# A change to a kernel

A Trainium2 kernel in Tile. Each change is traced through the code before it is run; then its result is given, and at the end why.

## The inputs

From the reference program:

~~~python
D_MODEL = 1024
BATCH = 1
SEQ = 512
DEPTH = 1
F32 = jnp.float32
EPS = 1e-6
MEM_LEN = 256
GRID_W = 64
CONV_W = 3
ML_HEADS = 4
ML_HEAD_DIM = 128
ML_WIDTH = ML_HEADS * ML_HEAD_DIM
ML_CHUNK = 64
NA_HEADS = 8
NA_HEAD_DIM = 64
NA_WIDTH = NA_HEADS * NA_HEAD_DIM
NA_WIN_ROWS_MAX = 8
NA_WIN_COLS = 16
XA_HEADS = 4
XA_HEAD_DIM = 128
XA_WIDTH = XA_HEADS * XA_HEAD_DIM
N_BRANCHES = 3
D_FF = 2816
IN_SPLITS = (ML_WIDTH, ML_WIDTH, ML_WIDTH, ML_WIDTH, 4 * ML_HEADS, 3 * NA_WIDTH, XA_WIDTH, N_BRANCHES * D_MODEL)
IN_WIDTH = sum(IN_SPLITS)
NEG_INIT = -1e30
kernel_name = "hybrid_mlstm_natten_memxattn_block"
_drawn_inputs = setup_inputs
def setup_inputs(seed: int = 0) -> dict:
    key = jax.random.key(seed)
    ks = jax.random.split(key, 24)
    def dense(k, shape, fan_in):
        return jax.random.normal(k, shape, F32) * (fan_in ** -0.5)
    def gain(k, shape):
        return 1.0 + 0.05 * jax.random.normal(k, shape, F32)
    def small(k, shape, scale):
        return scale * jax.random.normal(k, shape, F32)
    L = DEPTH
    return {
        "x": jax.random.normal(ks[0], (BATCH, SEQ, D_MODEL), F32),
        "mem": jax.random.normal(ks[1], (BATCH, MEM_LEN, D_MODEL), F32),
        "mix_norm_g": gain(ks[2], (L, D_MODEL)),
        "w_in": dense(ks[3], (L, D_MODEL, IN_WIDTH), D_MODEL),
        "b_ml_igate": small(ks[4], (L, 2, ML_HEADS), 0.1),
        "b_ml_fgate": jnp.linspace(3.0, 6.0, ML_HEADS, dtype=F32) + small(ks[5], (L, 2, ML_HEADS), 0.1),
        "w_ml_conv": dense(ks[6], (L, CONV_W, 2 * ML_WIDTH), CONV_W),
        "b_ml_conv": small(ks[7], (L, 2 * ML_WIDTH), 0.02),
        "ml_norm_g": gain(ks[8], (L, ML_WIDTH)),
        "na_rpb": small(ks[9], (L, NA_HEADS, 2 * NA_WIN_ROWS_MAX - 1, 2 * NA_WIN_COLS - 1), 0.1),
        "mem_norm_g": gain(ks[10], (L, D_MODEL)),
        "w_mem_kv": dense(ks[11], (L, D_MODEL, 2 * XA_WIDTH), D_MODEL),
        "b_merge_gate": small(ks[12], (L, N_BRANCHES * D_MODEL), 0.02),
        "w_br_ml": dense(ks[13], (L, ML_WIDTH, D_MODEL), ML_WIDTH),
        "w_br_na": dense(ks[14], (L, NA_WIDTH, D_MODEL), NA_WIDTH),
        "w_br_xa": dense(ks[15], (L, XA_WIDTH, D_MODEL), XA_WIDTH),
        "w_out": dense(ks[16], (L, D_MODEL, D_MODEL), D_MODEL),
        "ffn_norm_g": gain(ks[17], (L, D_MODEL)),
        "w_ffn_up": dense(ks[18], (L, D_MODEL, 2 * D_FF), D_MODEL),
        "w_ffn_conv": dense(ks[19], (L, CONV_W, D_FF), CONV_W),
        "b_ffn_conv": small(ks[20], (L, D_FF), 0.02),
        "w_ffn_down": dense(ks[21], (L, D_FF, D_MODEL), D_FF),
        "final_norm_g": gain(ks[22], (D_MODEL,)),
    }
def setup_inputs(seed=0):
    import zlib
    import numpy as np
    out = dict(_drawn_inputs(seed))
    spreads = {}
    factors = {'b_ml_igate': 36.913,
     'b_ml_conv': 8.0,
     'ml_norm_g': 14.486,
     'na_rpb': 26.037,
     'mem_norm_g': 8.0,
     'b_merge_gate': 8.0,
     'b_ffn_conv': 16.286,
     'ffn_norm_g': 4.592}
    for name, (base, spread) in spreads.items():
        noise = np.random.default_rng([zlib.crc32(name.encode()), seed]).standard_normal(out[name].shape)
        drawn = base * np.exp(spread * noise) if base else spread * noise
        out[name] = __import__('jax').numpy.asarray(drawn.astype(out[name].dtype))
    for name, factor in factors.items():
        out[name] = (out[name] * factor).astype(out[name].dtype)
    return out
~~~

## The kernel

This version passes the check below. Parts that the changes do not touch are left out, as marked.

~~~python
import math
from contextlib import ExitStack
import numpy as np
import concourse.bass as bass
import concourse.tile as tile
from concourse import mybir
from concourse.masks import make_identity
from concourse._compat import with_exitstack
F32 = mybir.dt.float32
F32R = mybir.dt.float32r
AF = mybir.ActivationFunctionType
ALU = mybir.AluOpType
AX = mybir.AxisListType
P = 128
S = 512
D = 1024
KT = D // P
NT = S // P
M = 256
# ... lines 20 to 33 stand in the diff
XSC = 128.0 ** -0.5
GK = math.sqrt(2.0 / math.pi) * 0.044715
GC = 1.0 / 0.044715
VEC = {}
_o = 0
for _n, _w in (("mix_g", 8), ("ffn_g", 8), ("mem_g", 8), ("fin_g", 8), ("mlw", 24), ("mlb", 8),
               ("mgb", 24), ("ffw", 66), ("ffb", 22), ("mlng", 4)):
    VEC[_n] = _o
    _o += _w
NVEC = _o
def block_list():
    L = []
    for i in range(4):
        L.append((("mlq", i), 1024))
    for f in range(4):
        L.append((("mlk", f), 1024))
    for c in range(4):
        n = 272 if c == 0 else 256
        for h in range(2):
            L.append((("tm", c, h), 4 * n))
    for n in ("xaq", "o", "memk", "memv", "naq", "nak"):
        for f in range(4):
            L.append(((n, f), 1024))
    for br in range(3):
        for fp in range(4):
            L.append((("g", br, 2 * fp), 1024))
            L.append((("g", br, 2 * fp + 1), 1024))
            L.append((("br", br, fp), 1024))
    for f in range(8):
        L.append((("out", f), 1024))
    for hh in range(2):
        for f in range(HF * hh, HF * (hh + 1)):
            L.append((("ua", f), 1024))
            L.append((("uu", f), 1024))
        for f in range(8):
            for i, n in ((0, 8), (1, 3)):
                L.append((("dn", hh, f, i), n * 128))
    return L
BLOCKS = block_list()
BINDEX = {}
_off = 0
for _i, (_k, _n) in enumerate(BLOCKS):
    BINDEX[_k] = (_i, _off, _n)
    _off += P * _n
WTOTAL = _off
BCOLS = {n: (lambda k: P) for n in ("mlk", "o", "xaq", "memk", "naq", "nak", "g", "out", "ua", "uu", "dn")}
BCOLS.update({n: (lambda k: 512) for n in ("mlq", "memv")})
BCOLS["tm"] = lambda k: 272 if k[1] == 0 else 256
BCOLS["br"] = lambda k: 256
@with_exitstack
def hybrid_block(ctx, tc, xT, memT, wflat, vecs, gbias, nabias, outa, outb):
    nc = tc.nc
# ... lines 86 to 92 stand in the diff
    atp = ctx.enter_context(tc.tile_pool(name="atp", bufs=4, space=bass.MemoryType.PSUM))
    dp = ctx.enter_context(tc.tile_pool(name="dp", bufs=1, space=bass.MemoryType.DRAM))
    uid = [0]
# ... lines 96 to 103 stand in the diff
        return tp.tile([P, 32], F32, tag="tiny", name=nm("y"), bufs=12)[:, :n]
    def mmps():
        return mmp.tile([P, 512], F32, tag="mm", name=nm("mm"))
    def atps():
        return atp.tile([P, 512], F32, tag="at", name=nm("at"))
    raws, split = {}, {}
    RAW_AHEAD, SPLIT_AHEAD = 3, 1
    st = {"raw": 0, "split": 0}
    def emit_raw(i):
        key, n = BLOCKS[i]
        _, off, _ = BINDEX[key]
        r = wp.tile([P, BW], F32, tag="raw", name=nm("wr"), bufs=3)
        src = wflat[off:off + P * n].rearrange("(p n) -> p n", p=P)
        if i == 0:
            for a, b in ((0, P), (P, n // 2), (n // 2, n)):
                SY.dma_start(r[:, a:b], src[:, a:b])
        else:
            SY.dma_start(r[:, :n], src)
# ... lines 122 to 127 left out
    def emit_split(i):
        key, n = BLOCKS[i]
        r = raws.pop(i)
        c, hs = halves(i)
        split[i] = []
        for a, b in hs:
            h = wp.tile([P, HWD], F32R, tag="hi", name=nm("wh"), bufs=4)
            l = wp.tile([P, HWD], F32R, tag="lo", name=nm("wl"), bufs=4)
            m = (b - a) * c
            for u, v in ((0, P), (P, m)) if i == 0 and a == 0 else ((0, m),):
                src = r[:, a * c + u:a * c + v]
                A.activation(h[:, u:v], src, AF.Copy)
                V.tensor_tensor(l[:, u:v], src, h[:, u:v].bitcast(F32), op=ALU.subtract)
            for k in range(a, b):
                q = slice((k - a) * c, (k - a + 1) * c)
                split[i].append((h[:, q], l[:, q]))
    def weights(key):
        i, _, n = BINDEX[key]
# ... lines 146 to 152 left out
    def mm3(ps, lh, ll, rh, rl, start, stop):
        PE.matmul(ps, lh, rh, start=start, stop=False)
        PE.matmul(ps, lh, rl, start=False, stop=False)
        PE.matmul(ps, ll, rh, start=False, stop=stop)
    def split_act(h, l, src, scale=1.0):
        A.activation(h, src, AF.Copy, scale=scale)
        V.scalar_tensor_tensor(l, src, scale, h.bitcast(F32), op0=ALU.mult, op1=ALU.subtract)
# ... lines 160 to 165 left out
    def load_x(k):
        if k < KT:
            t = scr()
            SY.dma_start(t, xT[:, k, :])
            xk.append(t)
    load_x(0)
    SY.dma_start(vec, vecs)
# ... lines 173 to 177 left out
    G.dma_start(gb, gbias.partition_broadcast(P))
# ... lines 179 to 181 left out
    G.memset(ones, 1.0)
    nhalf = cp.tile([P, 16], F32, name="nhalf")
    G.memset(nhalf, -0.5)
    tri, msk = [], []
    for d in range(2):
        sgn = 1 if d == 0 else -1
        t = cp.tile([P, P], F32, name=f"tri{d}")
        G.affine_select(out=t, in_=ones, compare_op=ALU.is_ge, fill=0.0, base=0,
                        pattern=[[sgn, P]], channel_multiplier=-sgn)
        tri.append(t)
        m = cp.tile([P, P], F32, name=f"msk{d}")
        G.memset(m, 0.0)
        G.affine_select(out=m, in_=m, compare_op=ALU.is_ge, fill=NEG, base=0,
                        pattern=[[sgn, P]], channel_multiplier=-sgn)
        msk.append(m)
    pads = []
    for i in range(2):
        t = cp.tile([P, 514], F32, name=f"pad{i}")
        G.memset(t[:, 0:1], 0.0)
        G.memset(t[:, 513:514], 0.0)
        pads.append(t)
    mgbh = cp.tile([P, 24], F32, name="mgbh")
    V.tensor_scalar(mgbh, vec[:, VEC["mgb"]:VEC["mgb"] + 24], 0.5, None, op0=ALU.mult)
    ngh = cp.tile([P, 4], F32, name="ngh")
    V.tensor_scalar(ngh, vec[:, VEC["mlng"]:VEC["mlng"] + 4], 0.5, None, op0=ALU.mult)
    def rstd_cols(acc, ntok, tag, n=D):
        nt = ntok // P
        ps = atps()
        for t in range(nt):
            PE.matmul(ps[:, t:t + 1], acc[:, t * P:(t + 1) * P], ones[:, 0:1], start=True, stop=True)
        v = tiny(nt)
        V.tensor_scalar(v, ps[:, :nt], 1.0 / n, EPS, op0=ALU.mult, op1=ALU.add)
        col = cp.tile([P, nt], F32, name=f"rc_{tag}")
        G.tensor_tensor(col, v, nhalf[:, :nt], op=ALU.pow)
        return col
    def rstd_row(col, ntok, tag):
        dg = scr(ntok)
        for t in range(ntok // P):
            V.tensor_scalar(dg[:, t * P:(t + 1) * P], ident, col[:, t:t + 1], None, op0=ALU.mult)
        pb = atps()
        PE.matmul(pb[:, :ntok], ones, dg, start=True, stop=True)
# ... lines 223 to 231 stand in the diff
        split_act(XH[k], XL[k], xk[k], vcol("mix_g", k))
        if k == 0:
            A.activation(acc, xk[k], AF.Square)
        else:
            sq = scr()
            A.activation(sq, xk[k], AF.Square)
            G.tensor_tensor(acc, acc, sq, op=ALU.add)
        load_x(k + 4)
    x_part(0)
    done = 1
    for k in range(KT):
        if k % 2 == 0:
            ws = weights(("mlq", k // 2))
        while done < min(KT, k + 1 + (k > 2)):
            x_part(done)
            done += 1
        if k == KT - 2:
            rc = rstd_cols(acc, S, "x")
        wh, wl = ws[k % 2]
        for f in range(4):
            fs = slice(f * P, (f + 1) * P)
            mm3(ps_q[f], wh[:, fs], wl[:, fs], XH[k], XL[k], k == 0, k == KT - 1)
            if k == KT - 1 and f == 0:
                rb = rstd_row(rc, S, "x")
    rcc = cp.tile([P, NT], F32, name="rcc")
    V.tensor_scalar(rcc, rc, C_ML, None, op0=ALU.mult)
    npad = [0]
    def conv(ps, rbt, w, b, i, n):
        pad = pads[npad[0] % 2]
        npad[0] += 1
        V.tensor_tensor(pad[:, 1:513], ps, rbt, op=ALU.mult)
        t1 = scr()
        A.activation(t1, pad[:, 0:512], AF.Identity, scale=vcol(w, i), bias=vcol(b, i))
# ... lines 265 to 291 stand in the diff
            t = scr()
# ... lines 293 to 309 stand in the diff
        if c == 3:
            mem_part()
        n = 272 if c == 0 else 256
        pss = [(mmps if c % 2 else atps)() for _ in range(NT)]
        for h in range(2):
            ws = weights(("tm", c, h))
            for t in range(NT):
                tsl = slice(t * P, (t + 1) * P)
                for k in range(4):
                    kk = 4 * h + k
                    ps = pss[t][:, :n]
                    mm3(ps, XH[kk][:, tsl], XL[kk][:, tsl], ws[k][0], ws[k][1], kk == 0, kk == KT - 1)
        for t in range(NT):
            ps = pss[t]
            if c == 0:
# ... lines 325 to 331 stand in the diff
    for t in range(NT):
# ... lines 333 to 349 stand in the diff
        T4 = lambda a: a.rearrange("p (t d h) -> p t d h", t=4, d=2)
        f = tiny(32)
        V.tensor_copy(T4(f), gv[:, :, :, 1, :])
        af = tiny(32)
        V.scalar_tensor_tensor(af, f, -1.0, f, op0=ALU.mult, op1=ALU.max)
        e = tiny(32)
        A.activation(e, af, AF.Exp, scale=-1.0)
        r = tiny(32)
        V.tensor_scalar(r, e, 2.0, None, op0=ALU.add)
        V.reciprocal(r, r)
        z = tiny(32)
        V.tensor_tensor(z, e, r, op=ALU.mult)
        z2 = tiny(32)
        V.tensor_tensor(z2, z, z, op=ALU.mult)
        p = tiny(32)
        V.tensor_scalar(p, z2, 1.0 / 15.0, None, op0=ALU.mult)
        for c in (13, 11, 9, 7, 5, 3):
            V.scalar_tensor_tensor(p, p, 1.0 / c, z2, op0=ALU.add, op1=ALU.mult)
        V.scalar_tensor_tensor(p, p, 1.0, z, op0=ALU.add, op1=ALU.mult)
        mn = tiny(32)
        V.tensor_scalar(mn, f, 0.0, None, op0=ALU.min)
        lf = cp.tile([P, 32], F32, name="lf")
        V.scalar_tensor_tensor(lf, p, -2.0, mn, op0=ALU.mult, op1=ALU.add)
        yield
        lfc = cp.tile([P, NT, 100], F32, name="lfc")
        G.memset(lfc, 0.0)
        for d in range(2):
            G.tensor_copy(lfc[:, :, 32 * d:32 * d + 4], T4(lf)[:, :, d, :])
            G.tensor_copy(lfc[:, :, 64 + 32 * d:68 + 32 * d], gv[:, :, d, 0, :])
        pl = atps()
        for t in range(NT):
            PE.matmul(pl[:100, t * P:(t + 1) * P], lfc[:, t, :], ident, start=True, stop=True)
        lr = scr()
        A.activation(lr[:36], pl[:36, :], AF.Copy)
        mr = scr()
        G.memset(mr[:64], 0.0)
        V.tensor_tensor_scan(mr[0:4, :], lr[0:4, :], pl[64:68, :], NEG, op0=ALU.add, op1=ALU.max)
        V.tensor_tensor_scan(mr[32:36, ::-1], lr[32:36, ::-1], pl[96:100, ::-1], NEG, op0=ALU.add, op1=ALU.max)
        yield
        pa = [atps(), atps()]
        for d in range(2):
            for t in range(NT):
                PE.matmul(pa[d][:36, t * P:(t + 1) * P], lfc[:, t, :36], tri[d], start=True, stop=True)
        rr = scr()
        rd = dp.tile([2, 4, S], F32, name="rd")
        for d in range(2):
            q = slice(32 * d, 32 * d + 4)
            V.tensor_tensor(rr[q, :], pa[d][q, :], mr[q, :], op=ALU.subtract)
            G.dma_start(rd[d], rr[q, :])
        yield
        pm = atps()
        for t in range(NT):
            PE.matmul(pm[:, t * 36:(t + 1) * 36], mr[:36, t * P:(t + 1) * P], ident[:36, :36], start=True, stop=True)
        em = cp.tile([P, NT, 36], F32, name="em")
        A.activation(em.rearrange("p t c -> p (t c)"), pm[:, :NT * 36], AF.Exp, scale=-1.0)
        pc = atps()
        pcv = pc[:, 0:32].rearrange("p (t d h) -> p t d h", t=4, d=2)
        for d in range(2):
            PE.matmul(pc[:, 16 * d:16 * d + 16], tri[d], T4(lf)[:, :, d, :], start=True, stop=True)
        PE.matmul(pc[:, 32:64], ones, lf, start=True, stop=True)
# ... lines 410 to 412 left out
        for d in range(2):
            V.tensor_tensor(bi[:, d, 0], gv[:, :, d, 0, :], pc[:, 16 * d:16 * d + 16].rearrange("p (t h) -> p t h", t=4),
                            op=ALU.subtract)
            for k in range(1, 4):
                if d == 0:
                    V.tensor_tensor(bi[:, 0, k, 0:4 - k], bi[:, 0, k - 1, 0:4 - k], tot[:, k - 1:3, 0, :], op=ALU.add)
                else:
                    V.tensor_tensor(bi[:, 1, k, k:4], bi[:, 1, k - 1, k:4], tot[:, 1:5 - k, 1, :], op=ALU.add)
        ml.update(rd=rd, em=em, bi=bi)
        yield
    def ml_all():
        yield from ml_prep()
        rd, em, bi = ml["rd"], ml["em"], ml["bi"]
# ... lines 426 to 463 stand in the diff
            V.tensor_tensor(den, den, emv[:, 0:9:8, h], op=ALU.max)
            V.reciprocal(den, den)
            A.activation(H[:, js], pv[:, 0, 0:128], AF.Copy, scale=den[:, 0:1])
            V.scalar_tensor_tensor(H[:, js], pv[:, 1, 0:128], den[:, 1:2], H[:, js], op0=ALU.mult, op1=ALU.add)
            sq = scr(128)
            A.activation(sq, H[:, js], AF.Square, accum_out=ss[:, J:J + 1])
        def normalise(H, ss):
            v = tiny(4)
            V.tensor_scalar(v, ss, 1.0 / 128.0, EPS, op0=ALU.mult, op1=ALU.add)
            rs = tiny(4)
            G.tensor_tensor(rs, v, nhalf[:, :4], op=ALU.pow)
            for J in range(NT):
                js = slice(J * P, (J + 1) * P)
                V.tensor_scalar(H[:, js], H[:, js], rs[:, J:J + 1], None, op0=ALU.mult)
        def emit_y(h, H):
            pt = atps()
            for J in range(NT):
# ... lines 481 to 496 stand in the diff
            if prev:
                values_J(h - 1, 3, E, *prev)
                normalise(*prev)
# ... lines 500 to 506 stand in the diff
            for J in range(1, NT):
                E2 = weights_J(h, J, R, rm, kq)
                if J == 3 and h < 3:
                    R, rm = load_R(h + 1)
                values_J(h, J - 1, E, H, ss)
                E = E2
                if J == 1 and prev:
                    emit_y(h - 1, prev[0])
                yield
            prev = (H, ss)
        values_J(3, 3, E, *prev)
        normalise(*prev)
# ... lines 519 to 534 stand in the diff
                V.tensor_tensor(k2[oth], kn[own], k2[own].bitcast(F32), op=ALU.subtract)
                V.tensor_tensor(QL[own], qn[own], q2[own].bitcast(F32), op=ALU.subtract)
                QS.append(q2)
# ... lines 538 to 544 stand in the diff
            QS, KS, QL = ops
            e, bp = (i // 2) % 2, i % 2
            es = slice(64 * e, 64 * e + 64)
            ps = atps()
            sm = scr()
            mx = tiny(2)
            for j in range(2):
                b = 2 * bp + j
                bs = slice(b * P, (b + 1) * P)
                ks = KS[e][:, :, CW[b]:CW[b] + 32]
                PE.matmul(ps[:, j * M:(j + 1) * M], QS[e][:, bs], ks, start=True, stop=False)
                PE.matmul(ps[:, j * M:(j + 1) * M], QL[es, bs], ks[es], start=False, stop=True)
            V.tensor_tensor(sm, ps, bt, op=ALU.add)
            smv = sm.rearrange("p (a b) -> p a b", a=2)
            V.tensor_reduce(mx, smv, axis=AX.X, op=ALU.max, negate=True)
            su = tiny(2)
            for j in range(2):
                A.activation(smv[:, j, :], smv[:, j, :], AF.Exp, bias=mx[:, j:j + 1], accum_out=su[:, j:j + 1])
# ... lines 563 to 566 left out
        def transposes(i, sm):
            pt = atps()
            for j in range(4):
                PE.transpose(pt[:, j * P:(j + 1) * P], sm[:, j * P:(j + 1) * P], ident)
            ptS = scr()
            if i % 2 == 0:
                A.activation(ptS, pt, AF.Copy)
            else:
                V.tensor_copy(ptS, pt)
            return ptS
        def values(i, ptS, py):
            h, e, bp = i // 2, (i // 2) % 2, i % 2
            es = slice(64 * e, 64 * e + 64)
            for j in range(4):
# ... lines 581 to 590 stand in the diff
        ops = prep(0)
        bt = bias_tile(0)
        sms, pts, py = {}, {}, None
        yield
        for t in range(n + 2):
            if t < n:
                nb = bias_tile(t + 1) if t + 1 < n else None
                sms[t] = scores(t, ops, bt)
                bt = nb
                if t % 4 == 3 and t + 1 < n:
                    ops = prep((t + 1) // 4)
            i = t - 2
            if 0 <= i:
                if i % 4 == 0:
                    py = atps().rearrange("p (b q) -> p b q", b=4)
                values(i, pts.pop(i), py)
                if i % 4 == 3:
                    store(i // 4, py)
            i = t - 1
# ... lines 610 to 628 stand in the diff
            for i in range(2):
                t = 2 * tq + i
                tsl = slice(t * P, (t + 1) * P)
                mm3(ps[:, i * M:(i + 1) * M], q[0][:, tsl], q[1][:, tsl], k[0], k[1], True, True)
            mx = tiny(2)
            psv = ps.rearrange("p (a b) -> p a b", a=2)
            V.tensor_reduce(mx, psv, axis=AX.X, op=ALU.max, negate=True)
            V.tensor_scalar(mx, mx, XSC, None, op0=ALU.mult)
            sm = scr()
            su = tiny(2)
            for i in range(2):
                A.activation(sm[:, i * M:(i + 1) * M], psv[:, i, :], AF.Exp, scale=XSC, bias=mx[:, i:i + 1],
                             accum_out=su[:, i:i + 1])
            V.reciprocal(su, su)
            for i in range(2):
                V.tensor_scalar(sm[:, i * M:(i + 1) * M], sm[:, i * M:(i + 1) * M], su[:, i:i + 1], None, op0=ALU.mult)
            return sm
        def transposes(tq, sm, pT):
            pt = atps()
            for i in range(2):
                for hf in range(2):
                    PE.transpose(pt[:, (2 * hf + i) * P:(2 * hf + i + 1) * P],
                                 sm[:, i * M + hf * P:i * M + (hf + 1) * P], ident)
            for hf in range(2):
                ms = slice(tq * M, (tq + 1) * M)
                split_act(pT[hf][0][:, ms], pT[hf][1][:, ms], pt[:, hf * M:(hf + 1) * M])
        def values(h, v, pT):
            py = atps()
# ... lines 657 to 664 stand in the diff
        for h in range(4):
            sm = [scores(tq, q, k) for tq in range(2)]
            if prev:
                values(h - 1, *prev)
            yield
            v = prep_v(h)
            pT = [[sp.tile([P, 516], F32R, tag="scr", name=nm("s"))[:, :S] for _ in range(2)] for _ in range(2)]
            for tq in range(2):
                transposes(tq, sm[tq], pT)
            prev = (v, pT)
            if h < 3:
# ... lines 676 to 679 left out
    gens = []
    quota = [0.0]
    def step(n=1):
        quota[0] += n
        while quota[0] >= 1 and gens:
            try:
                next(gens[0])
                quota[0] -= 1
            except StopIteration:
                gens.pop(0)
        if not gens:
            quota[0] = 0.0
# ... lines 692 to 701 stand in the diff
            mrb = rstd_row(mrc, M, "m")
        step(RB)
    for f in range(4):
        ps = proj(("o", f), XH, XL)
# ... lines 706 to 720 stand in the diff
        ws = weights(("memv", i))
        for t in range(2):
            tsl = slice(t * P, (t + 1) * P)
            for k in range(2):
                kk = 2 * i + k
# ... lines 726 to 745 stand in the diff
        while any(g.__name__ in names for g in gens):
            step(1)
# ... lines 748 to 759 stand in the diff
                f = 2 * fp + i
                ps = proj(("g", br, f), XH, XL)
                t = scr()
                V.tensor_tensor(t, ps, rb, op=ALU.mult)
                A.activation(t, t, AF.Tanh, scale=0.5, bias=mgbh[:, gi * 8 + f:gi * 8 + f + 1])
# ... lines 765 to 796 stand in the diff
        SY.dma_start(xr, xT[:, f, :])
        ps = proj(("out", f), GH, GL)
        V.tensor_tensor(x2[f], ps, xr, op=ALU.add)
        split_act(HH[f], HL[f], x2[f], vcol("ffn_g", f))
        if f == 0:
            A.activation(acc2, x2[f], AF.Square)
        else:
            sq = scr()
# ... lines 805 to 811 stand in the diff
        sq = scr(b - a)
        A.activation(sq, x2[f][:, a:b], AF.Square)
        ps = atps()
        for t in range(nt):
            PE.matmul(ps[:, t:t + 1], acc3[:, a + t * P:a + (t + 1) * P], ones[:, 0:1], start=True, stop=False)
            PE.matmul(ps[:, t:t + 1], sq[:, t * P:(t + 1) * P], ones[:, 0:1], start=False, stop=True)
        A.activation(x2[f][:, a:b], x2[f][:, a:b], AF.Copy, scale=vcol("fin_g", f))
        v = tiny(nt)
        V.tensor_scalar(v, ps[:, :nt], 1.0 / D, EPS, op0=ALU.mult, op1=ALU.add)
        col = tiny(nt)
        G.tensor_tensor(col, v, nhalf[:, :nt], op=ALU.pow)
# ... lines 823 to 830 left out
    def row_a(dg):
        n = S // 2
        pb = atps()
        PE.matmul(pb[:, :n], ones, dg, start=True, stop=True)
        rbs = scr(n)
        A.activation(rbs, pb[:, :n], AF.Copy)
        return rbs
    def finish_b(rbs):
        a, nt = S // 2, S // 2 // P
        pts = [[mmps(), atps()] for _ in range(nt)]
        def turn(t, i):
            q = slice(a + t * P, a + (t + 1) * P)
            PE.transpose(pts[t][i // 4][:, i % 4 * P:(i % 4 + 1) * P], x2[i][:, q], ident)
        col = last_tile(a, S)
        for t in range(nt):
            for i in range(KT):
                turn(t, i)
        for t in range(nt):
            for g in range(2):
                o = scr()
                if g:
                    V.tensor_scalar(o, pts[t][g], col[:, t:t + 1], None, op0=ALU.mult)
                else:
                    A.activation(o, pts[t][g], AF.Copy, scale=col[:, t:t + 1])
# ... lines 855 to 866 stand in the diff
                wa, wu = weights(("ua", f)), weights(("uu", f))
                pa, pu = mmps(), mmps()
                for k in range(KT):
                    if k < KT - 1:
                        mm3(pa, wa[k][0], wa[k][1], HH[k], HL[k], k == 0, False)
                for k in range(KT - 1):
                    mm3(pu, wu[k][0], wu[k][1], HH[k], HL[k], k == 0, False)
                k = KT - 1
                mm3(pa, wa[k][0], wa[k][1], HH[k], HL[k], False, True)
                rc2 = rstd_cols(acc2, S, "2")
                mm3(pu, wu[k][0], wu[k][1], HH[k], HL[k], False, True)
            else:
                pa = pa1 if f == 1 else proj(("ua", f), HH, HL)
            if f == 0:
                pa1 = proj(("ua", 1), HH, HL)
                rb2 = rstd_row(rc2, S, "2")
            c = conv(pa, rb2, "ffw", "ffb", f, FT)
            sq = scr()
            A.activation(sq, c, AF.Square)
            V.scalar_tensor_tensor(sq, sq, GC, c, op0=ALU.add, op1=ALU.mult)
            A.activation(sq, sq, AF.Tanh, scale=GK)
            V.scalar_tensor_tensor(c, sq, 1.0, c, op0=ALU.add, op1=ALU.mult)
            G.tensor_tensor(c, c, rb2, op=ALU.mult)
            if f > 0:
                pu = proj(("uu", f), HH, HL)
            V.tensor_tensor(c, pu, c, op=ALU.mult)
            split_act(UH[j], UL[j], c, 0.5)
        for f in range(KT):
            ws = weights(("dn", hh, f, 0)) + weights(("dn", hh, f, 1))
            last = hh == 1 and f == KT - 1
            for a, b in ((0, 256), (256, 512)) if last else ((0, 512),):
                ps = mmps()[:, :b - a]
                for k in range(HF):
                    mm3(ps, ws[k][0], ws[k][1], UH[k][:, a:b], UL[k][:, a:b], k == 0, k == HF - 1)
                    if last and a > 0 and k == 7:
                        rb3 = row_a(dg3)
                V.tensor_tensor(x2[f][:, a:b], ps, x2[f][:, a:b], op=ALU.add)
# ... lines 904 to 907 left out
            if hh == 1 and not last:
                if f == 0:
                    A.activation(acc3, x2[f], AF.Square)
                else:
                    sq = scr()
                    A.activation(sq, x2[f], AF.Square)
                    G.tensor_tensor(acc3, acc3, sq, op=ALU.add)
                A.activation(x2[f], x2[f], AF.Copy, scale=vcol("fin_g", f))
def _tiles(a):
    return a.reshape(-1, P, a.shape[1]).transpose(1, 0, 2)
def _layout(inp):
# ... lines 919 to 926 left out
    mkv = _tiles(inp["w_mem_kv"][0])
    br = [_tiles(inp[n][0]) for n in ("w_br_ml", "w_br_xa", "w_br_na")]
# ... lines 929 to 932 left out
    for key, n in BLOCKS:
# ... lines 934 to 939 left out
        elif kind == "tm":
            _, c, h = key
            ks = slice(4 * h, 4 * h + 4)
            if c == 0:
                b = np.concatenate([wi[:, ks, c_g:c_g + 16], wi[:, ks, c_v:c_v + 256]], axis=2)
            elif c == 1:
                b = wi[:, ks, c_v + 256:c_v + 512]
            else:
                b = wi[:, ks, c_nv + (c - 2) * 256:c_nv + (c - 1) * 256]
        elif kind == "memk":
            b = mkv[:, :, key[1] * P:(key[1] + 1) * P]
        elif kind == "memv":
            b = mkv[:, 2 * key[1]:2 * key[1] + 2, 512:1024]
# ... lines 953 to 956 left out
        elif kind == "br":
            b = br[key[1]][:, :, key[2] * 256:(key[2] + 1) * 256]
# ... lines 959 to 964 left out
        else:
            _, hh, f, i = key
            b = wd[:, HF * hh + 8 * i:HF * hh + 8 * i + n // P, f * P:(f + 1) * P]
        parts.append(np.ascontiguousarray(b).reshape(-1))
# ... lines 969 to 979 left out
    kk = np.arange(M)
    kr, kc = kk // 32, kk % 32
    nab = np.empty((8, P, 4, M), rpb.dtype)
    for b in range(4):
# ... lines 984 to 989 left out
        nab[:, :, b, :] = np.where(ok[None], rpb[:, dr, dc], rpb.dtype.type(NEG))
    xT = _tiles(np.ascontiguousarray(inp["x"][0].T))
    memT = _tiles(np.ascontiguousarray(inp["mem"][0].T))
    return {"xT": xT, "memT": memT, "wflat": wflat, "vecs": vecs, "gbias": gbias, "nabias": nab.reshape(8, P, 2, 2 * M).transpose(0, 2, 1, 3)}
def kernel(**inputs):
# ... lines 995 to 1000 left out
    oa = nc.dram_tensor("outa", (D, S // 2), F32, kind="ExternalOutput").ap()
    ob = nc.dram_tensor("outb", (S // 2, D), F32, kind="ExternalOutput").ap()
    with tile.TileContext(nc) as tc:
        hybrid_block(tc, outa=oa, outb=ob, **args)
    r = _run(nc, [arrays], core_ids=[0])
    res = r.results[0]
    return np.concatenate([res["outa"].T, res["outb"]], axis=0).reshape(1, S, D)
~~~

## The check

Each version is built for the chip and then run in the instruction-level simulator with its race detector on. The run must end, and the outputs must be finite and agree with the reference within bounds. A version can fail by a data race, a semaphore race, a deadlock, NaN or inf, wrong values, a read of memory that it has not written, or a refusal by the build. The simulator fills memory that was never written with NaN and refuses most reads of bytes that still belong to an earlier tile. Tile gives a tile its slot at its first write; tiles of one tag take their slots in the order in which the code first writes them, while other ready work may be reordered; a deadlock over slots is found when the kernel is built.

## Change 1, to the kernel above

~~~diff
--- before.py
+++ after.py
@@ -20,14 +20,14 @@
 DFF = 2816
 FT = DFF // P
 HF = FT // 2
-NU = 15
+NSL = 67
 RM, RB = 0.75, 1.4
 RATE = (0.85, 1.6, 0)
 EPS = 1e-6
 NEG = -1e30
 BW = 1088
 HWD = 544
-UNIT = 2064
+SLOT = 516
 ROWS, GW = 8, 64
 CW = (0, 8, 24, 32)
 C_ML = (128.0 ** -0.5) / 4.0
@@ -86,7 +86,7 @@
     V, A, G, PE, SY = nc.vector, nc.scalar, nc.gpsimd, nc.tensor, nc.sync
     cp = ctx.enter_context(tc.tile_pool(name="cp", bufs=1))
     wp = ctx.enter_context(tc.tile_pool(name="wp", bufs=3))
-    up = ctx.enter_context(tc.tile_pool(name="up", bufs=NU))
+    up = ctx.enter_context(tc.tile_pool(name="up", bufs=NSL))
     sp = ctx.enter_context(tc.tile_pool(name="sp", bufs=7))
     tp = ctx.enter_context(tc.tile_pool(name="tp", bufs=2))
     mmp = ctx.enter_context(tc.tile_pool(name="mmp", bufs=4, space=bass.MemoryType.PSUM))
@@ -96,8 +96,10 @@
     def nm(s):
         uid[0] += 1
         return f"{s}_{uid[0]}"
-    def unit(dt=F32):
-        return up.tile([P, UNIT], dt, tag="unit", name=nm("u"))
+    def slot(dt=F32, n=512):
+        return up.tile([P, SLOT], dt, tag="slot", name=nm("u"))[:, :n]
+    def slots(n, dt=F32):
+        return [slot(dt) for _ in range(n)]
     def scr(n=512):
         return sp.tile([P, 516], F32, tag="scr", name=nm("s"))[:, :n]
     def tiny(n):
@@ -223,9 +225,7 @@
         rb = cp.tile([P, ntok], F32, name=f"rb_{tag}", tag=f"rb{ntok}", bufs=2 if ntok == S else 1)
         A.activation(rb, pb[:, :ntok], AF.Copy)
         return rb
-    hx = [unit(F32R) for _ in range(4)]
-    XH = [hx[k // 4][:, (k % 4) * S:(k % 4 + 1) * S] for k in range(KT)]
-    XL = [hx[2 + k // 4][:, (k % 4) * S:(k % 4 + 1) * S] for k in range(KT)]
+    XH, XL = slots(KT, F32R), slots(KT, F32R)
     acc = cp.tile([P, S], F32, name="acc_x", tag="acc", bufs=1)
     ps_q = [mmps() for _ in range(4)]
     def x_part(k):
@@ -265,27 +265,26 @@
         V.scalar_tensor_tensor(t1, pad[:, 1:513], vcol(w, n + i), t1, op0=ALU.mult, op1=ALU.add)
         V.scalar_tensor_tensor(t1, pad[:, 2:514], vcol(w, 2 * n + i), t1, op0=ALU.mult, op1=ALU.add)
         return t1
-    def silu2(dst, sl, c):
+    def silu2(dst, c):
         th = scr()
         A.activation(th, c, AF.Tanh, scale=0.5)
         V.scalar_tensor_tensor(c, th, 1.0, c, op0=ALU.add, op1=ALU.mult)
-        split_act(dst[0][:, sl], dst[1][:, sl], c)
+        h, l = slots(2, F32R)
+        split_act(h, l, c)
+        dst.append((h, l))
     def proj(key, XHs, XLs, n=S):
         ws = weights(key)
         ps = mmps()
         for k in range(KT):
             mm3(ps[:, :n], ws[k][0], ws[k][1], XHs[k], XLs[k], k == 0, k == KT - 1)
         return ps
-    qT = [unit(F32R), unit(F32R)]
-    kT = [unit(F32R), unit(F32R)]
+    qT, kT = [], []
     for f in range(4):
-        silu2(qT, slice(f * S, (f + 1) * S), conv(ps_q[f], rb, "mlw", "mlb", f, 8))
+        silu2(qT, conv(ps_q[f], rb, "mlw", "mlb", f, 8))
     for f in range(4):
         ps = proj(("mlk", f), XH, XL)
-        silu2(kT, slice(f * S, (f + 1) * S), conv(ps, rb, "mlw", "mlb", 4 + f, 8))
-    mh_u, ml_u = unit(F32R), unit(F32R)
-    MH = [mh_u[:, k * M:(k + 1) * M] for k in range(KT)]
-    ML = [ml_u[:, k * M:(k + 1) * M] for k in range(KT)]
+        silu2(kT, conv(ps, rb, "mlw", "mlb", 4 + f, 8))
+    MH, ML = [], []
     macc = cp.tile([P, M], F32, name="acc_m")
     def mem_part():
         for kp in range(4):
@@ -293,17 +292,20 @@
             SY.dma_start(t.rearrange("p (k m) -> p k m", k=2), memT[:, 2 * kp:2 * kp + 2, :])
             sq = scr()
             A.activation(sq, t, AF.Square)
+            mh, mlo = slots(2, F32R)
             for i in range(2):
                 k = 2 * kp + i
+                MH.append(mh[:, i * M:(i + 1) * M])
+                ML.append(mlo[:, i * M:(i + 1) * M])
                 split_act(MH[k], ML[k], t[:, i * M:(i + 1) * M], vcol("mem_g", k))
                 if k == 0:
                     G.tensor_copy(macc, sq[:, :M])
                 else:
                     G.tensor_tensor(macc, macc, sq[:, i * M:(i + 1) * M], op=ALU.add)
     Gt = cp.tile([P, NT, 16], F32, name="Gt")
-    va_u = unit()
-    va = va_u.rearrange("p (t h c) -> p t h c", t=4, h=4)
-    G.memset(va[:, :, :, 128:129], C_ML)
+    va = [slot(n=SLOT).rearrange("p (h c) -> p h c", h=4) for _ in range(NT)]
+    for t in range(NT):
+        G.memset(va[t][:, :, 128:129], C_ML)
     nav_d = dp.tile([S, 512], F32, name="nav_d")
     nvs = [scr() for _ in range(NT)]
     for c in range(4):
@@ -325,7 +327,7 @@
                 V.scalar_tensor_tensor(Gt[:, t, :], ps[:, :16], rc[:, t:t + 1], gb, op0=ALU.mult, op1=ALU.add)
             if c < 2:
                 o = 16 if c == 0 else 0
-                A.activation(va[:, t, 2 * c:2 * c + 2, 0:128],
+                A.activation(va[t][:, 2 * c:2 * c + 2, 0:128],
                              ps[:, o:o + 256].rearrange("p (h c) -> p h c", h=2), AF.Copy, scale=rcc[:, t:t + 1])
             else:
                 A.activation(nvs[t][:, (c - 2) * 256:(c - 1) * 256], ps[:, :256], AF.Copy, scale=rc[:, t:t + 1])
@@ -333,17 +335,17 @@
         G.dma_start(nav_d[t * P:(t + 1) * P, :], nvs[t])
     vw = []
     def load_vwin():
-        vw.extend(unit() for _ in range(2))
+        vw.extend(slots(8))
         nav_v = nav_d.rearrange("(a r w) f -> a r w f", a=2, r=4)
         for b in range(4):
             for hf in range(2):
                 i = 2 * b + hf
                 for r in range(4):
-                    G.dma_start(vw[i // 4][r * 32:(r + 1) * 32, (i % 4) * 512:(i % 4 + 1) * 512],
+                    G.dma_start(vw[i][r * 32:(r + 1) * 32, :],
                                 nav_v[hf, r, CW[b]:CW[b] + 32, :])
     def vwin(b, hf, h):
         i = 2 * b + hf
-        return vw[i // 4][:, (i % 4) * 512 + h * 64:(i % 4) * 512 + (h + 1) * 64]
+        return vw[i][:, h * 64:(h + 1) * 64]
     ml = {}
     def ml_prep():
         gv = Gt.rearrange("p t (d k h) -> p t d k h", d=2, k=2)
@@ -426,38 +428,37 @@
         def load_R(h):
             R, rm = [], []
             for d in range(2):
-                t = tp.tile([P, S], F32, tag="R", name=nm("R"), bufs=4)
+                t = slot()
                 SY.dma_start(t, rd[d, h].partition_broadcast(P))
                 R.append(t)
-                t = tp.tile([P, S], F32, tag="R", name=nm("R"), bufs=4)
+                t = slot()
                 G.tensor_tensor(t.rearrange("p (j c) -> p j c", j=4), R[d].rearrange("p (j c) -> p j c", j=4),
                                 msk[d].unsqueeze(1).to_broadcast([P, 4, P]), op=ALU.add)
                 rm.append(t)
             return R, rm
         def kq_part(h, kq, s):
             ps = atps()
-            ks, qs = slice(h * S + s * P, h * S + (s + 1) * P), slice(h * S, (h + 1) * S)
-            mm3(ps, kT[0][:, ks], kT[1][:, ks], qT[0][:, qs], qT[1][:, qs], True, True)
-            A.activation(kq[:, s, :], ps, AF.Copy)
-        def slots(J):
+            ks = slice(s * P, (s + 1) * P)
+            mm3(ps, kT[h][0][:, ks], kT[h][1][:, ks], qT[h][0], qT[h][1], True, True)
+            A.activation(kq[s], ps, AF.Copy)
+        def terms(J):
             return [(0, s) for s in range(J + 1)] + [(1, s) for s in range(J, NT)]
         def weights_J(h, J, R, rm, kq):
             js = slice(J * P, (J + 1) * P)
             E = tp.tile([P, 5, P], F32, tag="E", name=nm("E"))
-            for i, (d, s) in enumerate(slots(J)):
+            for i, (d, s) in enumerate(terms(J)):
                 src = (rm if s == J else R)[d][:, js]
                 A.activation(E[:, i, :], src, AF.Exp, bias=bi[:, d, abs(J - s), s, h:h + 1])
-            V.tensor_tensor(E[:, 0:J + 1, :], E[:, 0:J + 1, :], kq[:, 0:J + 1, js], op=ALU.mult)
-            V.tensor_tensor(E[:, J + 1:5, :], E[:, J + 1:5, :], kq[:, J:4, js], op=ALU.mult)
+                V.tensor_tensor(E[:, i, :], E[:, i, :], kq[s][:, js], op=ALU.mult)
             return E
         def values_J(h, J, E, H, ss):
             js = slice(J * P, (J + 1) * P)
             ps = atps()
             pv = ps[:, :260].rearrange("p (d c) -> p d c", d=2)
             for d in range(2):
-                lst = [(i, s) for i, (dd, s) in enumerate(slots(J)) if dd == d]
+                lst = [(i, s) for i, (dd, s) in enumerate(terms(J)) if dd == d]
                 for n, (i, s) in enumerate(lst):
-                    PE.matmul(pv[:, d, 0:129], E[:, i, :], va[:, s, h, 0:129], start=n == 0, stop=n == len(lst) - 1)
+                    PE.matmul(pv[:, d, 0:129], E[:, i, :], va[s][:, h, 0:129], start=n == 0, stop=n == len(lst) - 1)
             den = tiny(2)
             A.activation(den, pv[:, :, 128], AF.Abs)
             emv = em[:, J, :].rearrange("p (a b) -> p a b", b=4)
@@ -481,16 +482,15 @@
                 js = slice(J * P, (J + 1) * P)
                 PE.transpose(pt[:, js], H[:, js], ident)
             y = scr()
-            V.scalar_tensor_tensor(y, pt, ngh[:, h:h + 1], so[0][:, h * S:(h + 1) * S], op0=ALU.mult, op1=ALU.mult)
-            hs = slice(h * S, (h + 1) * S)
-            if not yml:
-                yml.extend([unit(F32R), unit(F32R)])
-            split_act(yml[0][:, hs], yml[1][:, hs], y)
+            V.scalar_tensor_tensor(y, pt, ngh[:, h:h + 1], so[h], op0=ALU.mult, op1=ALU.mult)
+            yh, yl = slots(2, F32R)
+            split_act(yh, yl, y)
+            yml.append((yh, yl))
         prev = None
         E = None
         R, rm = load_R(0)
         for h in range(4):
-            kq = unit()[:, :4 * S].rearrange("p (s j) -> p s j", s=4)
+            kq = slots(4)
             for s in range(2):
                 kq_part(h, kq, s)
             yield
@@ -500,7 +500,7 @@
             for s in range(2, 4):
                 kq_part(h, kq, s)
             yield
-            H = tp.tile([P, S], F32, tag="H", name=nm("H"), bufs=2)
+            H = slot()
             ss = tiny(4)
             E = weights_J(h, 0, R, rm, kq)
             yield
@@ -519,16 +519,15 @@
         yield
         emit_y(3, prev[0])
         yield
-    def na_all(nq, nk, yh, yl):
+    def na_all(nq, nk, ys):
         def prep(hp):
-            qn = nq[:, hp * S:(hp + 1) * S]
-            kn = nk[:, hp * S:(hp + 1) * S]
-            QL = tp.tile([P, S], F32R, tag="H", name=nm("QL"), bufs=2)
+            qn, kn = nq[hp], nk[hp]
+            QL = slot(F32R)
             QS, KS = [], []
             for e in range(2):
                 own, oth = slice(64 * e, 64 * e + 64), slice(64 - 64 * e, 128 - 64 * e)
-                q2 = tp.tile([P, S], F32R, tag="R", name=nm("QS"), bufs=4)
-                k2 = tp.tile([P, S], F32R, tag="R", name=nm("KS"), bufs=4)
+                q2 = slot(F32R)
+                k2 = slot(F32R)
                 A.activation(q2[own], qn[own], AF.Copy)
                 A.activation(k2[own], kn[own], AF.Copy)
                 A.activation(q2[oth], qn[own], AF.Copy)
@@ -538,7 +537,7 @@
                 KS.append(k2.rearrange("p (r w) -> p r w", r=ROWS))
             return QS, KS, QL
         def bias_tile(i):
-            bt = tp.tile([P, 2 * M], F32, tag="nab", name=nm("nab"))
+            bt = slot()
             SY.dma_start(bt, nabias[i // 2, i % 2])
             return bt
         def scores(i, ops, bt):
@@ -581,10 +580,11 @@
                 b, hf = 2 * bp + j // 2, j % 2
                 PE.matmul(py[es, b, :], vwin(b, hf, h), ptS[:, j * P:(j + 1) * P], start=hf == 0, stop=hf == 1)
         def store(hp, py):
-            hs = slice(hp * S, (hp + 1) * S)
+            yh, yl = slots(2, F32R)
+            ys.append((yh, yl))
             pyv = py.rearrange("p b (r c) -> p b r c", r=ROWS)
-            yhv = yh[:, hs].rearrange("p (r b c) -> p b r c", r=ROWS, b=4)
-            ylv = yl[:, hs].rearrange("p (r b c) -> p b r c", r=ROWS, b=4)
+            yhv = yh.rearrange("p (r b c) -> p b r c", r=ROWS, b=4)
+            ylv = yl.rearrange("p (r b c) -> p b r c", r=ROWS, b=4)
             A.activation(yhv, pyv, AF.Copy)
             V.tensor_tensor(ylv, pyv, yhv.bitcast(F32), op=ALU.subtract)
         n = 16
@@ -610,19 +610,20 @@
             if 0 <= i < n:
                 pts[i] = transposes(i, sms.pop(i))
             yield
-    def xa_all(xq, mk, mv, yh, yl):
-        rt = lambda: tp.tile([P, S], F32R, tag="R", name=nm("X"), bufs=4)
-        vv = lambda a: a.rearrange("p (m c) -> p m c", m=2)
+    def xa_all(xq, mk, mv, ys):
+        rt = lambda: slot(F32R)
         def prep(h):
             q, k = (rt(), rt()), rt()
-            split_act(q[0], q[1], xq[:, h * S:(h + 1) * S])
+            split_act(q[0], q[1], xq[h])
             k = (k[:, :M], k[:, M:])
-            split_act(k[0], k[1], mk[:, h * M:(h + 1) * M])
+            split_act(k[0], k[1], mk[h])
             return q, k
         def prep_v(h):
             v = rt()
             v = (v[:, :M], v[:, M:])
-            split_act(vv(v[0]), vv(v[1]), vv(mv)[:, :, h * P:(h + 1) * P])
+            for m in range(2):
+                ms = slice(m * P, (m + 1) * P)
+                split_act(v[0][:, ms], v[1][:, ms], mv[m][:, h * P:(h + 1) * P])
             return v
         def scores(tq, q, k):
             ps = atps()
@@ -657,8 +658,9 @@
             for hf in range(2):
                 vs = slice(hf * P, (hf + 1) * P)
                 mm3(py, v[0][:, vs], v[1][:, vs], pT[hf][0], pT[hf][1], hf == 0, hf == 1)
-            hs = slice(h * S, (h + 1) * S)
-            split_act(yh[:, hs], yl[:, hs], py)
+            yh, yl = slots(2, F32R)
+            split_act(yh, yl, py)
+            ys.append((yh, yl))
         q, k = prep(0)
         yield
         prev = None
@@ -692,10 +694,10 @@
     yml = []
     so = []
     gens.append(ml_all())
-    xq = unit()
+    xq = slots(4)
     for f in range(4):
         ps = proj(("xaq", f), XH, XL)
-        V.tensor_tensor(xq[:, f * S:(f + 1) * S], ps, rb, op=ALU.mult)
+        V.tensor_tensor(xq[f], ps, rb, op=ALU.mult)
         if f == 2:
             mrc = rstd_cols(macc, M, "m")
         if f == 3:
@@ -706,15 +708,14 @@
         t = scr()
         V.tensor_tensor(t, ps, rb, op=ALU.mult)
         A.activation(t, t, AF.Tanh, scale=0.5)
-        if not so:
-            so.append(unit())
-        V.tensor_scalar(so[0][:, f * S:(f + 1) * S], t, 1.0, None, op0=ALU.add)
+        so.append(slot())
+        V.tensor_scalar(so[f], t, 1.0, None, op0=ALU.add)
         step(RB)
-    mkv = unit()
-    mk, mv = mkv[:, 0:1024], mkv[:, 1024:2048]
+    mk_s, mv = slots(2), slots(2)
+    mk = [mk_s[h // 2][:, (h % 2) * M:(h % 2 + 1) * M] for h in range(4)]
     for f in range(4):
         ps = proj(("memk", f), MH, ML, M)
-        V.tensor_tensor(mk[:, f * M:(f + 1) * M], ps[:, :M], mrb, op=ALU.mult)
+        V.tensor_tensor(mk[f], ps[:, :M], mrb, op=ALU.mult)
         step(RM)
     pss = [mmps() for _ in range(2)]
     for i in range(4):
@@ -726,20 +727,21 @@
                 mm3(pss[t], MH[kk][:, tsl], ML[kk][:, tsl], ws[k][0], ws[k][1], kk == 0, kk == KT - 1)
         step(RM)
     for t in range(2):
-        A.activation(mv[:, t * 512:(t + 1) * 512], pss[t], AF.Copy, scale=mrc[:, t:t + 1])
-    nq, nk = unit(), unit()
+        A.activation(mv[t], pss[t], AF.Copy, scale=mrc[:, t:t + 1])
+    nq, nk = slots(4), []
     rv = lambda a: a.rearrange("p (r b c) -> p b r c", r=ROWS, b=4)
     for f in range(4):
         ps = proj(("naq", f), XH, XL)
-        V.tensor_tensor(nq[:, f * S:(f + 1) * S].rearrange("p (b r c) -> p b r c", r=ROWS, b=4), rv(ps), rv(rb),
+        V.tensor_tensor(nq[f].rearrange("p (b r c) -> p b r c", r=ROWS, b=4), rv(ps), rv(rb),
                         op=ALU.mult)
         step(RB)
     for f in range(4):
         ps = proj(("nak", f), XH, XL)
-        V.scalar_tensor_tensor(nk[:, f * S:(f + 1) * S], ps, 0.125, rb, op0=ALU.mult, op1=ALU.mult)
+        nk.append(slot())
+        V.scalar_tensor_tensor(nk[f], ps, 0.125, rb, op0=ALU.mult, op1=ALU.mult)
         step(RB)
     mg = []
-    mgv = lambda f: mg[f // 4][:, (f % 4) * S:(f % 4 + 1) * S]
+    mgv = lambda f: mg[f]
     ys = {0: yml}
     tags = {0: ("ml_all",), 1: ("xa_all",), 2: ("na_all",)}
     def drain(names):
@@ -748,12 +750,12 @@
     for br in range(3):
         gi = (0, 2, 1)[br]
         if br == 0:
-            ys[1] = [unit(F32R), unit(F32R)]
-            gens.append(xa_all(xq, mk, mv, *ys[1]))
+            ys[1] = []
+            gens.append(xa_all(xq, mk, mv, ys[1]))
         if br == 1:
             load_vwin()
-            ys[2] = [unit(F32R), unit(F32R)]
-            gens.append(na_all(nq, nk, *ys[2]))
+            ys[2] = []
+            gens.append(na_all(nq, nk, ys[2]))
         for fp in range(4):
             tg = []
             for i in range(2):
@@ -765,32 +767,25 @@
                 tg.append(t)
                 step(RATE[br])
             drain(tags[br])
-            if br == 0 and not mg:
-                mg.extend([unit(), unit()])
-            yh, yl = ys[br]
             ws = weights(("br", br, fp))
             for i in range(2):
                 f = 2 * fp + i
                 ps = mmps()
                 for k in range(4):
-                    ks, fs = slice(k * S, (k + 1) * S), slice(i * P, (i + 1) * P)
-                    mm3(ps, ws[k][0][:, fs], ws[k][1][:, fs], yh[:, ks], yl[:, ks], k == 0, k == 3)
+                    fs = slice(i * P, (i + 1) * P)
+                    mm3(ps, ws[k][0][:, fs], ws[k][1][:, fs], ys[br][k][0], ys[br][k][1], k == 0, k == 3)
                 if br == 0:
+                    mg.append(slot())
                     V.scalar_tensor_tensor(mgv(f), tg[i], 1.0, ps, op0=ALU.add, op1=ALU.mult)
                 else:
                     V.scalar_tensor_tensor(tg[i], tg[i], 1.0, ps, op0=ALU.add, op1=ALU.mult)
                     G.tensor_tensor(mgv(f), mgv(f), tg[i], op=ALU.add)
             step(RATE[br])
-    mhu = [unit(F32R) for _ in range(4)]
-    GH = [mhu[k // 4][:, (k % 4) * S:(k % 4 + 1) * S] for k in range(KT)]
-    GL = [mhu[2 + k // 4][:, (k % 4) * S:(k % 4 + 1) * S] for k in range(KT)]
+    GH, GL = slots(KT, F32R), slots(KT, F32R)
     for k in range(KT):
         split_act(GH[k], GL[k], mgv(k), 0.5)
-    x2u = [unit(), unit()]
-    x2 = [x2u[f // 4][:, (f % 4) * S:(f % 4 + 1) * S] for f in range(KT)]
-    h2 = [unit(F32R) for _ in range(4)]
-    HH = [h2[k // 4][:, (k % 4) * S:(k % 4 + 1) * S] for k in range(KT)]
-    HL = [h2[2 + k // 4][:, (k % 4) * S:(k % 4 + 1) * S] for k in range(KT)]
+    x2 = slots(KT)
+    HH, HL = slots(KT, F32R), slots(KT, F32R)
     acc2 = cp.tile([P, S], F32, name="acc_2", tag="acc", bufs=1)
     for f in range(KT):
         xr = scr()
@@ -805,7 +800,6 @@
             A.activation(sq, x2[f], AF.Square)
             G.tensor_tensor(acc2, acc2, sq, op=ALU.add)
     acc3 = cp.tile([P, S], F32, name="acc_3", tag="acc", bufs=1)
-    x2v = [u[:, :4 * S].rearrange("p (f s) -> p f s", f=4) for u in x2u]
     def last_tile(a, b):
         nt = (b - a) // P
         f = KT - 1
@@ -855,12 +849,9 @@
                 SY.dma_start(outb[t * P:(t + 1) * P, g * 512:(g + 1) * 512], o)
         for i in range(KT):
             (V, G)[i % 2].tensor_tensor(x2[i][:, :a], x2[i][:, :a], rbs, op=ALU.mult)
-        for i in range(0, KT, 4):
-            SY.dma_start(outa[i * P:(i + 4) * P, :].rearrange("(f p) s -> p f s", p=P), x2v[i // 4][:, :, :a])
+            SY.dma_start(outa[i * P:(i + 1) * P, :], x2[i][:, :a])
     for hh in range(2):
-        gu = [unit(F32R) for _ in range(6)]
-        UH = [gu[k // 4][:, (k % 4) * S:(k % 4 + 1) * S] for k in range(HF)]
-        UL = [gu[3 + k // 4][:, (k % 4) * S:(k % 4 + 1) * S] for k in range(HF)]
+        UH, UL = slots(HF, F32R), slots(HF, F32R)
         for j in range(HF):
             f = HF * hh + j
             if f == 0:
~~~

### Trace

1. Hunks in order.
   - Constants: `NSL = 67`, `SLOT = 516` replace 15 units of 2064 columns.
   - Pool `up` gets `bufs=NSL`; helpers `slot` and `slots`, tag "slot".
   - XH/XL: 16 slots. `silu2` takes a pair per head; qT/kT become lists of pairs.
   - MH/ML: two slots per `kp`. `va`: four 516-wide slots. `vw`: eight slots.
   - `load_R`, kq and H move from tags R, unit and H to slots; local `slots(J)` becomes `terms(J)`; the E product runs per term.
   - yml, QL, QS, KS, `bias_tile`, na/xa outputs, xq, so, mk/mv, nq/nk and mg become slots.
   - GH/GL, x2, HH/HL, UH/UL: one slot each. `x2v` goes; `outa` is stored by eight DMAs.

2. Space. Before: 15 × 2064 × 4 = 123,840 bytes per partition. After: 67 × 516 × 4 = 138,288, so +14,448. Tags R (4), H (2) and nab (2), each 2048 bytes, disappear: −16,384. Net −1,936. If 2064 rounds up to 2080, the new pool takes 139,360 and the net is still −864. The sum shrinks.

3. Names. Does any call still reach the old `slots(J)`? `weights_J` and `values_J` both use `terms(J)`, and nothing in `ml_all` binds `slots`, so `kq = slots(4)` reaches the outer helper. `mem_part` names its low half `mlo`, leaving the dict `ml` alone. Printed uses of `unit` and `x2v` are all replaced.

4. Slots are taken at first write, in code order, so a deadlock needs more than 67 tiles that are written and still to be accessed at some code point. Generator timing is needed. `ml_all` has 5 yields in `ml_prep`, 6 per head and 2 at the end: 31. Head h covers nexts 6+6h to 11+6h. Cumulative quota: xaq 5.6, o 11.2, memk 14.2, memv 17.2, naq 22.8, nak 28.4.

5. Live before the generators: XH/XL 16, qT/kT 16, MH/ML 8, va 4 = 44. xq makes 48. At next 6, early in o: R/rm 4, kq 4, one so or two: 57 or 58. Next 7 runs `kq_part(0, kq, 3)`, the last read of `qT[0]` and `kT[0]`: −4. At next 11: 16+12+8+4+4+4 = 48 static, plus kq, H and R. `load_R(1)` follows `weights_J(0, 3, ...)`, whose E is the last reader of old R and kq, so at most 9 more: 57.

6. Middle trip, next 14 in memk: 16 + 8 (heads 2, 3) + 8 + va 4 + xq 4 + so 4 + mk 2 = 46; R 4, kq 4, H 2 give 56. Next 15 runs `emit_y(0, ...)` and adds yh/yl: 58. After memv, MH/ML drop 8 and mv adds 2. At the end of nak, next 28: XH/XL 16, va 4, xq 4, so 1, mk/mv 4, nq/nk 8, R 4, kq 4, H 1, yml 6 = 52.

7. Branch loop. Draining `ml_all` leaves 16+4+4+8+8 = 40. mg grows to 8, giving 48, and xa holds q, k and v (4) plus ys[1] up to 8: at most 60 even without counting xq as dying. At br 1 yml is dead; `load_vwin` adds 8: 16 + xq at most 4 + 4 + 8 + 8 + 8 + 4 + 8 = 60. na adds 5 operands and 2 bias tiles to 48 after the xa drain: 55. Each later `prep` follows the last `scores` of the previous pair, and ys[2] grows by 2 as nq and nk each lose one. A few yields in xa stand in left-out lines, but the bounds assume the worst overlap there.

8. Tail. GH/GL 16 + mg 8 fits; GH/GL 16 + x2 8 + HH/HL 16 = 40; x2 8 + HH/HL 16 + U 22 = 46. The second U set is written after the `dn` products of hh 0 in code order. No point exceeds 60.

9. Is every byte written before it is read? `va[t]`: `G.memset(va[t][:, :, 128:129], C_ML)` writes four columns; c = 0 and 1 write `2*c:2*c+2, 0:128`, covering heads 0–3; 4 × 129 = 516. MH: i = 0 and 1 write columns 0–255 and 256–511. mk_s: f = 0..3 maps to `h // 2` and `h % 2`. vw: four DMAs of 32 partitions. q2 and k2: own and oth halves. xa v: m = 0, 1 fill 0–127 and 128–255 of each half. Columns 512–515 of other slots are sliced off.

10. Index equality in `weights_J`. J = 0: terms (0,0),(1,0)…(1,3); the old second product used `kq[:, 0:4]`, the same s. J = 2: s = 0,1,2 then 2,3, matching `0:3` and `2:4`. J = 3: 0–3, then 3. E has five planes and each is multiplied once, in place, after its own Exp; the dependency goes through the tile E.

11. List reads before append? `so[h]` is read from next 15, while o ends at 11 nexts with four entries. `nk.append(slot())` precedes its write, and na starts at br 1. `ys[br][k]` is read after `drain(tags[br])`, so four pairs exist; `yml` likewise. `mg.append` runs for f = 0..7 in br 0 before the later adds.

12. Legality and output. Operands stay in SBUF or PSUM on the same engines, with start partitions unchanged; GpSimd gets only SBUF slots. DMA loads land in SBUF. `SY.dma_start(outa[i * P:(i + 1) * P, :], x2[i][:, :a])` is [128, 256] on both sides and follows the multiply of the same tile. The Trainium skill's VectorE page says its DRAIN does not protect a same-engine read after write; here Tile's tracked dependency covers E, since both accesses name the same tile.

13. Weighing. No fault was found. The riskiest change is the slot count, where a hold past 67 could deadlock the build; `load_R` following `weights_J` and the death of `qT[h]`/`kT[h]` at the fourth `kq_part` keep the peak near 60. The forecast is a pass, with residual doubt on left-out lines that could still name `x2v` or old units.

Verdict before the run: it passes the check (chance of passing: 90 in 100).

### Result

The version passed the check.

## Why change 1 passed

A near version was refused by the build:

~~~text
ValueError: Not enough space for pool "tp" with 6.5 kb per partition, max_allocated=0 in MemoryType.SB. There was 6.46875 kb per partition left
  Pool allocated at kernel.py:91
  line 995, in kernel: hybrid_block(tc, outa=oa, outb=ob, **args)
~~~

From that version to this one:

~~~diff
--- before.py
+++ after.py
@@ -21,5 +21,5 @@
 FT = DFF // P
 HF = FT // 2
-NSL = 68
+NSL = 67
 RM, RB = 0.75, 1.4
 RATE = (0.85, 1.6, 0)
~~~

The tightest place is SBUF space, and `NSL = 67` keeps it right. The near version differs only in `NSL = 68` and was refused at pool "tp": 6.5 kb wanted, 6.46875 kb left, 32 bytes short.

The printed tags of `tp` give that size: E is 2 × 2560 bytes and tiny 12 × 128, together 6656 bytes. This holds only because tags R, H and nab, 16,384 bytes, moved into slots.

A slot is `SLOT = 516` fp32 columns, 2064 bytes, or 2080 if padded to 32 bytes. Dropping one slot leaves 8688 or 8704 bytes before `tp`, so 2032 or 2048 remain after it. The rule, that all SBUF pools open at once must fit in the partition together, fits the message.

The opposite limit is slots held at once. The printed code needs at most 60 at the branch loop, below 67. `load_R(h + 1)` follows the last `weights_J` of head h, so the old R, rm and kq can be released first. How few slots would deadlock the build is not run.

On a chip. No chip run of this version is shown, and a pass in the simulator leaves that open.

The trace in hindsight. The forecast was right. Step 2 decided space, and its −1,936 and −864 bytes recount correctly; steps 4 to 8 decided slot lifetimes.

Step 4 is false: "5 yields in `ml_prep`" and "31". The printed lines show 4, and 4 + 24 + 2 = 30, so head h covers nexts 5+6h to 10+6h. Every use of a next number tied to a point in `ml_all` follows it. Step 5's "At next 6" is next 5, which the quota of 5.6 puts at the end of xaq, not early in o, and its "At next 11" is next 10. Step 6's "next 14 in memk" is next 13. At step 6's "next 28" the last `weights_J` of head 3 has run, so R and kq are dead and 44 slots remain, not 52. Step 5's "Next 7 runs `kq_part(0, kq, 3)`" is next 6. Step 6's "Next 15 runs `emit_y(0, ...)`" is next 14, and so is step 11's "from next 15". The bound of 60 stands.

Step 7 rests partly on left-out xa lines. The pass settles the doubts on leftover names and on build deadlock.

To carry over. When large tiles are cut into many slots and other tags are folded in, total the pools in bytes with padding and count the tiles live at the busiest point of the code. The slot count must satisfy both limits.
